# A change to a kernel

A Trainium2 kernel in raw Bass. Each change is traced through the code before it is run; then its result is given, and at the end why.

## The inputs

From the reference program:

~~~python
D_MODEL = 1024
BATCH = 1
SEQ = 1024
DEPTH = 1
D_MIX = D_MODEL
ATTN_WIDTH = D_MIX // 2
CONV_WIDTH = D_MIX - ATTN_WIDTH
DV = 128
N_ATTN_HEADS = ATTN_WIDTH // DV
DK = DV // 2
ROT_DIM = DK // 4
ROPE_THETA = 500000.0
Q_COLS = N_ATTN_HEADS * 2 * DK
K_COLS = N_ATTN_HEADS * 2 * DK
V_COLS = N_ATTN_HEADS * DV
IN_COLS = Q_COLS + K_COLS + V_COLS + 3 * CONV_WIDTH
CONV_K = 3
Q_BLOCK = 128
NORM_EPS = 1e-6
N_GROUPS = 4
EXPERTS_PER_GROUP = 8
N_EXPERTS = N_GROUPS * EXPERTS_PER_GROUP
TOP_K = 2
D_FF_EXPERT = D_MODEL // 2
MOE_BLOCK = 256
kernel_name = "hymba_diffattn_shortconv_hiermoe"
_drawn_inputs = setup_inputs
def setup_inputs(seed: int = 0) -> dict:
    key = jax.random.key(seed)
    ks = jax.random.split(key, 24)
    f32 = jnp.float32
    def nrm(k, shape, scale):
        return jax.random.normal(k, shape, f32) * scale
    def gain(k, shape):
        return 1.0 + 0.02 * jax.random.normal(k, shape, f32)
    x = jax.random.normal(ks[0], (BATCH, SEQ, D_MODEL), f32)
    offsets = jax.random.randint(ks[1], (BATCH, 1), 0, 1024, dtype=jnp.int32)
    positions = (offsets + jnp.arange(SEQ, dtype=jnp.int32)[None, :]).astype(jnp.int32)
    return {
        "x": x,
        "positions": positions,
        "attn_norm_gain": gain(ks[2], (DEPTH, D_MODEL)),
        "w_in": nrm(ks[3], (DEPTH, D_MODEL, IN_COLS), D_MODEL ** -0.5),
        "q_norm_gain": gain(ks[4], (DEPTH, DK)),
        "k_norm_gain": gain(ks[5], (DEPTH, DK)),
        "lambda_q1": nrm(ks[6], (DEPTH, DK), 0.1),
        "lambda_k1": nrm(ks[7], (DEPTH, DK), 0.1),
        "lambda_q2": nrm(ks[8], (DEPTH, DK), 0.1),
        "lambda_k2": nrm(ks[9], (DEPTH, DK), 0.1),
        "subln_gain": gain(ks[10], (DEPTH, DV)),
        "conv_w": nrm(ks[11], (DEPTH, CONV_K, CONV_WIDTH), CONV_K ** -0.5),
        "conv_out_gain": gain(ks[12], (DEPTH, CONV_WIDTH)),
        "w_out": nrm(ks[13], (DEPTH, D_MIX, D_MODEL), D_MIX ** -0.5),
        "ffn_norm_gain": gain(ks[14], (DEPTH, D_MODEL)),
        "w_group_router": nrm(ks[15], (DEPTH, D_MODEL, N_GROUPS), D_MODEL ** -0.5),
        "w_expert_router": nrm(ks[16], (DEPTH, N_GROUPS, D_MODEL, EXPERTS_PER_GROUP), D_MODEL ** -0.5),
        "w_gate": nrm(ks[17], (DEPTH, N_EXPERTS, D_MODEL, D_FF_EXPERT), D_MODEL ** -0.5),
        "w_up": nrm(ks[18], (DEPTH, N_EXPERTS, D_MODEL, D_FF_EXPERT), D_MODEL ** -0.5),
        "w_down": nrm(ks[19], (DEPTH, N_EXPERTS, D_FF_EXPERT, D_MODEL), D_FF_EXPERT ** -0.5),
    }
def setup_inputs(seed=0):
    import zlib
    import numpy as np
    out = dict(_drawn_inputs(seed))
    spreads = {}
    factors = {'q_norm_gain': 3.172,
     'k_norm_gain': 3.496,
     'lambda_q1': 2.882,
     'lambda_k2': 6.07,
     'subln_gain': 11.991,
     'conv_out_gain': 10.747,
     'ffn_norm_gain': 6.108}
    for name, (base, spread) in spreads.items():
        noise = np.random.default_rng([zlib.crc32(name.encode()), seed]).standard_normal(out[name].shape)
        drawn = base * np.exp(spread * noise) if base else spread * noise
        out[name] = __import__('jax').numpy.asarray(drawn.astype(out[name].dtype))
    for name, factor in factors.items():
        out[name] = (out[name] * factor).astype(out[name].dtype)
    return out
~~~

## The kernel

This version passes the check below. Parts that the changes do not touch are left out, as marked.

~~~python
from contextlib import ExitStack
import concourse.bass as bass
from concourse import mybir
F32 = mybir.dt.float32
F32R = mybir.dt.float32r
BF16 = mybir.dt.bfloat16
U32 = mybir.dt.uint32
I32 = mybir.dt.int32
ALU = mybir.AluOpType
ACT = mybir.ActivationFunctionType
AX = mybir.AxisListType
P = 128
# ... lines 13 to 37 left out
MASKED = -1e30
SLOTS = 96
MORE = (T - 1) // SLOTS
SPARE = (T * TOP_K - E) // SLOTS
BLOCKS = E + SPARE
NO_TOKEN = T
KB = 1024
RING = 15
HI = 4
def tile_order():
    order = []
    for e in range(E):
        order += [(e, q) for q in range(4)]
        order += [(e - 1, q) for q in (4, 5)] if e >= 1 else []
    return order + [(E - 1, q) for q in (4, 5)]
ORDER = tile_order()
PLACE = {tile: i for i, tile in enumerate(ORDER)}
class Shared:
    pass
class Order:
    def __init__(self, eng, sem):
        self.eng, self.sem, self.n, self.start, self.i, self.steps = eng, sem, 0, 0, None, 0
    def value(self, n):
        return self.start + n if self.i is None else self.i * self.steps + (self.start + n)
    def mark(self, ins):
        ins.then_inc(self.sem, 1)
        self.n += 1
        return self.n
    def wait(self, n):
        self.eng.wait_ge(self.sem, self.value(n))
    def then(self, ins):
        self.wait(self.mark(ins))
    def enter(self, i, steps):
        self.start, self.n, self.i, self.steps = self.start + self.n, 0, i, steps
    def leave(self, times):
        assert self.n == self.steps, (self.n, self.steps)
        self.start, self.n, self.i = self.start + times * self.steps, 0, None
def layer_kernel(nc, x, positions, attn_norm_gain, w_in, q_norm_gain, k_norm_gain, lambda_q1,
                 lambda_k1, lambda_q2, lambda_k2, subln_gain, conv_w, conv_out_gain, w_out,
                 ffn_norm_gain, w_group_router, w_expert_router, w_gate, w_up, w_down, out):
    ctx = ExitStack()
    with ctx:
        base = nc.sbuf_base
        slab = 207 * KB
        ctx.enter_context(nc.sbuf_tensor("slab", [P, slab], mybir.dt.uint8))
        base = -(-base // 32) * 32
        def at(name, kb, shape, dtype=F32):
            return nc.alloc_sbuf_tensor_at(name, shape, dtype, offset=base + int(kb * KB))
        ps = ctx.enter_context(nc.psum_tensor("banks", [P, 8, 512], F32))
        def sem(name):
            return ctx.enter_context(nc.semaphore(name))
        xn2_rows = nc.dram_tensor("xn2_rows", [T, D], F32, kind="Internal").ap()
# ... lines 90 to 97 stand in the diff
        sin2 = at("sin2", 2, [P, NT, ROT])
        qk_gain = at("qk_gain", 2.5, [P, 2, 2, DK])
        conv_taps = at("conv_taps", 3.5, [P, CT, 4])
        sub_gain = at("sub_gain", 3.625, [P, 1])
        neg_lam = at("neg_lam", 3.65625, [P, 1])
        neg_half = at("neg_half", 3.6875, [P, NT])
        ones_col = at("ones_col", 3.71875, [P, 1])
        eps_qk = at("eps_qk", 3.75, [P, NT])
        eps_o = at("eps_o", 3.78125, [P, 1])
        rstd_c = at("rstd_c", 4, [P, NT])
        pos_i = at("pos_i", 4.03125, [P, NT], I32)
        inv_var = at("inv_var", 4.03125, [P, NT])
        rstd_x = at("rstd_x", 4.0625, [P, NT])
        ss_x = at("ss_x", 4.09375, [P, NT])
        ang = at("ang", 4.125, [P, NT, 8])
        angc = at("angc", 4.375, [P, NT, 8])
        turns = at("turns", 4.625, [P, NT, 8])
        lam4 = at("lam4", 5, [P, 4, DK])
        lamt = at("lamt", 6, [P, DK])
        posf = at("posf", 6.25, [P, NT])
        freqs = at("freqs", 6.3125, [P, 8])
        lamd = at("lamd", 6.375, [P, 4])
        xT_hi = [at(f"xT_hi{h}", 8 + 32 * h, [P, KC, T // 2], F32R) for h in range(2)]
        xT_lo = [at(f"xT_lo{h}", 24 + 32 * h, [P, KC, T // 2], F32R) for h in range(2)]
        kvq = at("kvq", 72, [P, NT, 2048])
        kvq_r = at("kvq_r", 72, [P, NT, 2048], F32R)
        mixC = at("mixC", 136, [P, CT, T])
        x_stage = [at(f"x_stage{t}", 76 + 8 * (NT - 1 - t), [P, D]) for t in range(NT)]
        xn = [at(f"xn{b}", 72 + 8 * b, [P, D]) for b in range(2)]
        gain1_c = at("gain1_c", 3.8125, [P, KC])
        squares = at("squares", 96, [P, D])
        q_raw = at("q_raw", 152, [P, KC, 3, P])
        q_lo = at("q_lo", 152, [P, KC, 3 * P], F32R)
        q_hi = at("q_hi", 164, [P, KC, 3 * P], F32R)
        c_raw = [at(f"c_raw{b}", 176 + 4 * b, [P, KC, P]) for b in range(2)]
        c_lo = [at(f"c_lo{b}", 176 + 4 * b, [P, KC, P], F32R) for b in range(2)]
        c_hi = [at(f"c_hi{b}", 184 + 4 * b, [P, KC, P], F32R) for b in range(2)]
        c_sb = at("c_sb", 192, [P, 512])
        cu = at("cu", 194, [P, 514])
        conv_sq = at("conv_sq", 196.5, [P, T])
        bz_sq = at("bz_sq", 200.5, [P, 512])
        qk_scaled = at("qk_scaled", 202.5, [P, 4, DK])
        qk_sq = at("qk_sq", 203.5, [P, 4, DK])
        rot_a = at("rot_a", 204.5, [P, 4, ROT])
        rot_b = at("rot_b", 204.75, [P, 4, ROT])
        k_tm = [at(f"k_tm{b}", (205, 5)[b], [P, 2, 2, DK]) for b in range(2)]
        wo_hi = [at(f"wo_hi{n}", 40 - 32 * n, [P, CT, D], F32R) for n in range(2)]
        wo_lo = [at(f"wo_lo{n}", 56 - 32 * n, [P, CT, D], F32R) for n in range(2)]
        wo_raw = [at(f"wo_raw{n}", 56 - 32 * n, [P, CT, D]) for n in range(2)]
        probs = [at(f"probs{b}", 152 + 4 * b, [P, T]) for b in range(2)]
        probs1 = at("probs_m1", 160, [P, T])
        q_dup = [at(f"q_dup{b}", 1.5 + b, [P, 2, 2, DK]) for b in range(2)]
# ... lines 150 to 187 left out
        silu = at("silu", 190, [SLOTS, FF])
        y_sb = [at(f"y_sb{b}", 192 + 4 * b, [SLOTS, D]) for b in range(2)]
        table_i = at("table_i", 200, [SLOTS, BLOCKS], U32)
        table_w = at("table_w", 200.25, [SLOTS, BLOCKS])
        spare_xT = at("spare_xT", 168, [P, KC, SLOTS])
        spare_hT = at("spare_hT", 171, [P, FC, SLOTS])
        idx_spare = at("idx_spare", 200.5, [SLOTS, 1], U32)
        w_spare = at("w_spare", 200.53125, [SLOTS, 1])
        spare_n = at("spare_n", 200.5625, [P, 1], I32)
        spare_e = at("spare_e", 200.59375, [P, SPARE], I32)
        kept = [[4.0625, 5.0], [5.5, 6.5], [205.5625, 206.5]]
        hot = place(at, kept, "hot", [P, TOP_K, NT, E], BF16)
        iota_r = place(at, kept, "iota_r", [P, SLOTS])
        place_1 = place(at, kept, "place_1", [P, TOP_K, E])
        iota_f = place(at, kept, "iota_f", [P, E])
        key = place(at, kept, "key", [P, E])
        el = place(at, kept, "el", [P, E])
        cnt = place(at, kept, "cnt", [P, E])
        sum_a = place(at, kept, "sum_a", [P, E], BF16)
        weight = place(at, kept, "weight", [P, TOP_K, NT])
        slot = place(at, kept, "slot", [P, TOP_K, NT])
        tok = place(at, kept, "tok", [P, NT])
        group_max = place(at, kept, "group_max", [P, 1])
        low = place(at, kept, "low", [P, 1])
        top = place(at, kept, "top", [P, TOP_K])
        shifted_g = place(at, kept, "shifted_g", [P, GROUPS])
        outside = place(at, kept, "outside", [P, GROUPS])
        gate_sum = place(at, kept, "gate_sum", [P, NT])
        ratio_2 = place(at, kept, "ratio_2", [P, NT])
        gate_all = place(at, kept, "gate_all", [P, NT])
        gain2_c = place(at, kept, "gain2_c", [P, KC])
        iota_b = at("iota_b", 1.5, [P, SPARE])
        full = at("full", 1.625, [P, MORE])
        table_parts = sem("table_parts")
        table_summed = sem("table_summed")
        loaded = [sem(f"loaded{r}") for r in range(RING)]
        hi_ready = sem("hi_ready")
        lo_ready = sem("lo_ready")
        used = sem("used")
        def load_part(eng, e, q, buffer, done):
            if q < 4:
                rows_of = (w_gate, w_up)[q % 2][0, bass.ds(e, 1)].rearrange("a (p c) n -> p (a c) n", c=KC)
                eng.dma_start(buffer[:].rearrange("p (c n) -> p c n", c=4),
                              rows_of[:, 4 * (q // 2):4 * (q // 2) + 4, :]).then_inc(done, 16)
            else:
                rows_of = w_down[0, bass.ds(e, 1)].rearrange("a (p c) n -> p (a c) n", c=FC)
                eng.dma_start(buffer[:].rearrange("p (c n) -> p c n", c=2),
                              rows_of[:, 2 * (q - 4):2 * (q - 4) + 2, :]).then_inc(done, 16)
        def load_tile(eng, i):
            e, q = ORDER[i]
            load_part(eng, e, q, raw[i % RING], loaded[i % RING])
# ... lines 239 to 245 stand in the diff
        s.conv_w, s.conv_out_gain, s.w_out, s.ffn_norm_gain = conv_w, conv_out_gain, w_out, ffn_norm_gain
        s.w_group_router, s.w_expert_router, s.out_rows, s.xn2_rows = w_group_router, w_expert_router, out_rows, xn2_rows
        s.cos2, s.sin2, s.qk_gain, s.conv_taps, s.sub_gain = cos2, sin2, qk_gain, conv_taps, sub_gain
        s.neg_lam, s.neg_half, s.ones_col, s.eps_qk, s.eps_o = neg_lam, neg_half, ones_col, eps_qk, eps_o
        s.rstd_c, s.pos_i, s.rstd_x, s.ss_x, s.ang, s.angc = rstd_c, pos_i, rstd_x, ss_x, ang, angc
        s.turns, s.lam4, s.lamt, s.posf, s.freqs, s.lamd = turns, lam4, lamt, posf, freqs, lamd
        s.xT_hi, s.xT_lo, s.kvq, s.kvq_r, s.mixC = xT_hi, xT_lo, kvq, kvq_r, mixC
        s.x_stage, s.xn, s.gain1_c, s.squares = x_stage, xn, gain1_c, squares
        s.q_raw, s.q_lo, s.q_hi, s.c_raw, s.c_lo, s.c_hi = q_raw, q_lo, q_hi, c_raw, c_lo, c_hi
        s.c_sb, s.cu, s.conv_sq, s.bz_sq = c_sb, cu, conv_sq, bz_sq
        s.qk_scaled, s.qk_sq, s.rot_a, s.rot_b, s.k_tm = qk_scaled, qk_sq, rot_a, rot_b, k_tm
        s.wo_hi, s.wo_lo, s.wo_raw, s.probs, s.probs1, s.q_dup = wo_hi, wo_lo, wo_raw, probs, probs1, q_dup
        s.mapsT, s.qt_hi, s.qt_lo, s.ma_hi, s.ma_lo = mapsT, qt_hi, qt_lo, ma_hi, ma_lo
        s.mc_hi, s.mc_lo, s.h_sb, s.hn, s.hnT = mc_hi, mc_lo, h_sb, hn, hnT
        s.gain2, s.w_route, s.logits, s.o_sb, s.o_sq, s.inv_var = gain2, w_route, logits, o_sb, o_sq, inv_var
        s.qk_ss, s.qk_rstd, s.neg_max, s.sums, s.inv_sums = qk_ss, qk_rstd, neg_max, sums, inv_sums
        s.ratio, s.o_ss, s.o_rstd, s.h_ss, s.h_rstd = ratio, o_ss, o_rstd, h_ss, h_rstd
        s.load_tile, s.load_part = load_tile, load_part
        s.landed, s.used = landed, used
        s.at, s.in_slot, s.entry, s.places_a, s.chosen_a = at, in_slot, entry, places_a, chosen_a
        s.hot, s.place_1, s.iota_f, s.key, s.el, s.sum_a = hot, place_1, iota_f, key, el, sum_a
        s.iota_r, s.tok, s.weight, s.slot = iota_r, tok, weight, slot
        s.group_max, s.low, s.top, s.shifted_g, s.outside = group_max, low, top, shifted_g, outside
        s.gate_sum, s.ratio_2, s.gate_all, s.gain2_c = gate_sum, ratio_2, gate_all, gain2_c
        s.cnt, s.iota_b, s.full, s.rows = cnt, iota_b, full, rows
        s.hi_ready, s.w_lo, s.raw, s.w_hi, s.lo_ready = hi_ready, w_lo, raw, w_hi, lo_ready
        s.loaded, s.table_parts, s.table_summed, s.table_i = loaded, table_parts, table_summed, table_i
        s.table_w = table_w
        s.spare_n, s.spare_e, s.idx_spare = spare_n, spare_e, idx_spare
        s.w_spare, s.y_sb, s.hidT_hi, s.rT_hi, s.silu = w_spare, y_sb, hidT_hi, rT_hi, silu
        s.hidT_lo, s.rT_lo, s.hid, s.spare_xT = hidT_lo, rT_lo, hid, spare_xT
        s.spare_hT = spare_hT
        s.rows_in = [sem(f"rows_in{b}") for b in range(2)]
        x = experts(nc, sem, s)
# ... lines 280 to 286 stand in the diff
    taps_in = sem("taps_in")
    x_in = [sem(f"x_in{n}") for n in range(5)]
    qw_in = sem("qw_in")
    cw_in = [sem(f"cw_in{b}") for b in range(2)]
    wo_in = [sem(f"wo_in{n}") for n in range(2)]
    h_in = [sem(f"h_in{b}") for b in range(2)]
    gain2_in = sem("gain2_in")
    route_in = sem("route_in")
    h_stored = [sem(f"h_stored{b}") for b in range(2)]
    hn_stored = sem("hn_stored")
    consts = sem("consts")
    x_squared = sem("x_squared")
    x_rstd_ready = sem("x_rstd_ready")
    xn_ready = sem("xn_ready")
    xn_turned = sem("xn_turned")
    xhi_ready = sem("xhi_ready")
    xlo_ready = sem("xlo_ready")
    angles_ready = sem("angles_ready")
    sines_ready = sem("sines_ready")
    tables_ready = sem("tables_ready")
    lam_dots = sem("lam_dots")
    lam_exp = sem("lam_exp")
    q_hi_ready = sem("q_hi_ready")
    q_lo_ready = sem("q_lo_ready")
    c_hi_ready = sem("c_hi_ready")
    c_lo_ready = sem("c_lo_ready")
    projected = sem("projected")
    qk_squared = sem("qk_squared")
    v_copied = sem("v_copied")
    ss_ready = sem("ss_ready")
    qk_rstd_ready = sem("qk_rstd_ready")
    qk_read = sem("qk_read")
    rotated = sem("rotated")
    qk_done = sem("qk_done")
    k_turned = sem("k_turned")
    k_hi_ready = sem("k_hi_ready")
    k_ready = sem("k_ready")
    unit_done = sem("unit_done")
    c_copied = sem("c_copied")
    cu_ready = sem("cu_ready")
    bz_ready = sem("bz_ready")
    bz_squared = sem("bz_squared")
    sq_added = sem("sq_added")
    conv_summed = sem("conv_summed")
    conv_mean = sem("conv_mean")
    conv_rstd = sem("conv_rstd")
    q_doubled = sem("q_doubled")
    q_turned = sem("q_turned")
    qt_hi_ready = sem("qt_hi_ready")
    qt_ready = sem("qt_ready")
    scores = [sem(f"scores{m}") for m in range(2)]
    max_ready = [sem(f"max_ready{m}") for m in range(2)]
# ... lines 339 to 451 left out
    with nc.Block() as block:
# ... lines 453 to 544 left out
        def _(pool):
            own = Order(pool, pool_own)
            def rstd_x(t):
                pool.wait_ge(x_squared, t + 1)
                own.then(pool.tensor_scalar(s.ss_x[:, t:t + 1], s.ss_x[:, t:t + 1], 1.0 / D, EPS, ALU.mult, ALU.add))
                pool.tensor_tensor(s.rstd_x[:, t:t + 1], s.ss_x[:, t:t + 1], s.neg_half[:, t:t + 1], ALU.pow).then_inc(x_rstd_ready, 1)
            def rotate(p):
# ... lines 552 to 556 left out
                pool.wait_ge(rotated, p)
                own.mark(pool.tensor_tensor(s.rot_a[:], qk[:, :, 0:ROT],
                                            s.cos2[:, i:i + 1, :].to_broadcast([P, 4, ROT]), ALU.mult))
                own.mark(pool.tensor_tensor(s.rot_b[:, :, 0:half], qk[:, :, half:ROT],
                                            s.sin2[:, i:i + 1, 0:half].to_broadcast([P, 4, half]), ALU.mult))
                own.then(pool.tensor_tensor(s.rot_b[:, :, half:ROT], qk[:, :, 0:half],
                                            s.sin2[:, i:i + 1, half:ROT].to_broadcast([P, 4, half]), ALU.mult))
                pool.tensor_tensor(qk[:, :, 0:ROT], s.rot_a[:], s.rot_b[:], ALU.add).then_inc(rotated, 1)
            def rstd_qk(p):
                b = p % 2
                pool.wait_ge(ss_ready, p + 1)
                own.then(pool.tensor_tensor(s.qk_rstd[:, b, :], s.qk_ss[:, b, :], s.eps_qk[:, 0:4], ALU.add))
                pool.tensor_tensor(s.qk_rstd[:, b, :], s.qk_rstd[:, b, :], s.neg_half[:, 0:4], ALU.pow).then_inc(qk_rstd_ready, 1)
            def square_bz(n):
                m, _, half = unit(n)
                cols = half_cols(half)
                done = 2 * m + half + 1
                bz = s.mixC[:, m, cols]
                pool.wait_ge(bz_ready, done)
                if m == 0:
                    pool.tensor_tensor(s.conv_sq[:, cols], bz, bz, ALU.mult).then_inc(bz_squared, 1)
                else:
                    pool.wait_ge(sq_added, done - 3)
                    pool.tensor_tensor(s.bz_sq[:], bz, bz, ALU.mult).then_inc(bz_squared, 1)
                    pool.wait_ge(bz_squared, done)
                    pool.tensor_tensor(s.conv_sq[:, cols], s.conv_sq[:, cols], s.bz_sq[:], ALU.add).then_inc(sq_added, 1)
            def double_q(g):
                t, h = tile_head(g)
                if g < 2:
                    pool.wait_ge(rotated, PROJ)
                    pool.wait_ge(qk_read, PROJ)
                if g < HEADS * 2:
                    pool.wait_ge(qk_done, 2 * (NT * h + t) + 2)
                if g >= 2:
                    pool.wait_ge(q_turned, g - 1)
                pool.tensor_copy(s.q_dup[g % 2][:], q_of(t, h).unsqueeze(2).to_broadcast([P, 2, 2, DK])).then_inc(q_doubled, 1)
            def rstd_o(g):
                c = slice(g % 2, g % 2 + 1)
                pool.wait_ge(o_squared, g + 1)
                t = tile_head(g)[0]
                own.then(pool.tensor_scalar(s.o_rstd[:, c], s.o_ss[:, c], s.eps_o[:], s.inv_var[:, t:t + 1], ALU.add, ALU.mult))
                pool.tensor_tensor(s.o_rstd[:, c], s.o_rstd[:, c], s.neg_half[:, 0:1], ALU.pow).then_inc(o_rstd_ready, 1)
            def rstd_h(i):
                c = slice(i % 2, i % 2 + 1)
                pool.wait_ge(h_squared, i + 1)
                if i == NT - 1:
                    pool.wait_ge(h_squared, i + 2)
                    own.then(pool.tensor_tensor(s.h_ss[:, c], s.h_ss[:, c], s.h_ss[:, 1 - i % 2:2 - i % 2], ALU.add))
                own.then(pool.tensor_tensor(s.h_rstd[:, c], s.h_ss[:, c], s.eps_qk[:, 0:1], ALU.add))
                pool.tensor_tensor(s.h_rstd[:, c], s.h_rstd[:, c], s.neg_half[:, 0:1], ALU.pow).then_inc(h_rstd_ready, 1)
            own.mark(pool.memset(ident[:], 0.0))
# ... lines 608 to 620 stand in the diff
            pool.affine_select(out=s.before_b[:], in_=s.before_b[:], compare_op=ALU.is_gt, fill=0.0, base=0,
                               pattern=[[1, P]], channel_multiplier=-1).then_inc(consts, 1)
            own.mark(pool.memset(s.eps_o[:], EPS * DV))
            pool.memset(s.ones_col[:], 1.0).then_inc(consts, 1)
            own.then(pool.memset(s.ones_b[:], 1.0))
            rstd_x(4)
            rstd_x(5)
            for p in range(PROJ):
                rotate(p)
                rstd_qk(p)
                if p < 2:
                    rstd_x(6 + p)
                if p == PROJ - 1:
                    for g in range(4):
                        double_q(g)
                for n in units_after(p):
                    if unit(n)[1] == "b":
                        square_bz(n)
            def iota(out, pattern, base, per_partition=0):
                return pool.iota(out, pattern=pattern, base=base, channel_multiplier=per_partition,
                                 allow_small_or_imprecise_dtypes=True)
            def route_constants():
                own.then(iota(s.iota_f[:], [[1, E]], 0))
                pool.tensor_scalar(s.iota_f[:], s.iota_f[:], 1.0 / 64, None, ALU.mult).then_inc(route_consts, 1)
                for i in range(NT):
                    iota(s.tok[:, i:i + 1], [[0, 1]], TILES[i] * P - NO_TOKEN, 1).then_inc(route_consts, 1)
                iota(s.iota_r[:], [[1, SLOTS]], 0).then_inc(route_consts, 1)
                pool.wait_ge(route_in, 16 * (2 + GROUPS))
                pool.tensor_tensor(s.w_route[:], s.w_route[:], s.gain2_c[:].unsqueeze(2).to_broadcast([P, KC, GROUPS + E]),
                                   ALU.mult).then_inc(route_consts, 1)
            for g in range(SLOTS_2):
                if g == 2:
                    pool.wait_ge(conv_mean, 1)
                    pool.tensor_tensor(s.rstd_c[:], s.rstd_c[:], s.neg_half[:], ALU.pow).then_inc(conv_rstd, 1)
                if g >= 2:
                    rstd_o(g - 2)
                if 2 <= g and g + 2 < SLOTS_2:
                    double_q(g + 2)
                if turn_a_at(g) is not None:
                    rstd_h(turn_a_at(g))
                if g == 4:
                    route_constants()
            rstd_o(SLOTS_2 - 2)
            rstd_h(NT - 2)
            rstd_o(SLOTS_2 - 1)
            rstd_h(NT - 1)
            for n in range(2):
                q = slice(n * P // 2, (n + 1) * P // 2)
                hn = s.hn[:].rearrange("p c q -> p q c")[:, q, :]
                pool.wait_ge(last_scaled, n + 1)
                pool.wait_ge(gain2_in, 16)
# ... lines 672 to 923 left out
        def _(dve):
            own = Order(dve, dve_own)
            do = own.then
# ... lines 927 to 1050 left out
            def choose_group(i):
# ... lines 1052 to 1061 left out
                do(dve.tensor_scalar(s.outside[:], key[:, 0:GROUPS], low, MASKED, gt, mul))
# ... lines 1063 to 1070 left out
            def choose_second(i):
                do(dve.scalar_tensor_tensor(el[:], s.hot[:, 0, i, :], 2 * MASKED, el[:], mul, add))
# ... lines 1073 to 1083 left out
            def fill_entries(i0, i1):
                n = i1 - i0
                for k in range(TOP_K):
                    for j, values in enumerate((s.tok[:, i0:i1], s.weight[:, k, i0:i1])):
                        own.mark(dve.tensor_tensor(s.entry[k][:, i0:i1, j, :], s.hot[:, k, i0:i1, :],
# ... lines 1089 to 1100 left out
            def slots_first():
                for k in range(TOP_K):
                    own.mark(dve.tensor_tensor(s.in_slot[k][:, 0:FIRST, :], s.slot[:, k, 0:FIRST].unsqueeze(2).to_broadcast([P, FIRST, SLOTS]),
                                               s.iota_r[:].unsqueeze(1).to_broadcast([P, FIRST, SLOTS]), eq))
            def place_tile(i):
# ... lines 1106 to 1108 left out
                for k in range(TOP_K):
                    own.mark(dve.tensor_scalar(s.in_slot[k][:, i, :], s.iota_r[:], s.slot[:, k, i:i + 1], None, eq))
# ... lines 1111 to 1128 left out
            def finish_parts():
                own.wait(own.n)
# ... lines 1131 to 1139 left out
            for j in range(8):
                own.mark(dve.memset(s.freqs[:, j:j + 1], float(THETA) ** (-(2 * j) / ROT)))
# ... lines 1142 to 1180 left out
            own.mark(dve.tensor_scalar(s.sub_gain[:], s.sub_gain[:], (1.0 - LAMBDA_INIT) * DV ** 0.5, None, ALU.mult))
# ... lines 1182 to 1283 left out
            for i in range(AHEAD):
                split_lo(i)
            dve.wait_ge(route_consts, NT + 5)
            later.vector(dve)
            spare.vector(dve)
        @block.tensor
        def _(pe):
            def turn_x(t):
                a, _ = x_banks(t)
                pe.wait_ge(xn_ready, t + 1)
                if t >= 2:
                    pe.wait_ge(xlo_ready, t - 1 if t < 5 else t)
                for c in range(KC):
                    ins = pe.transpose(ps[:, a + c // 4, (c % 4) * P:(c % 4 + 1) * P], s.xn[t % 2][:, c * P:(c + 1) * P], ident[:])
                ins.then_inc(xn_turned, 1)
            def project(p):
                h, t = head_tile(p)
                hi, lo = tile_of(s.xT_hi, t), tile_of(s.xT_lo, t)
                if p < NT:
                    pe.wait_ge(xlo_ready, p + 1)
                if p >= 2:
                    pe.wait_ge(qk_read, p - 1)
                o = ps[:, p % 2, 0:3 * P]
                for c in range(KC):
                    if t == 0:
                        pe.wait_ge(q_lo_ready, KC * h + c + 1)
                    pe.matmul(o, hi[:, c, :], s.q_hi[:, c, :], start=(c == 0), stop=False)
                    pe.matmul(o, hi[:, c, :], s.q_lo[:, c, :], start=False, stop=False)
                    ins = pe.matmul(o, lo[:, c, :], s.q_hi[:, c, :], start=False, stop=(c == KC - 1))
                ins.then_inc(projected, 1)
            def multiply_unit(n, parts=(0, 1)):
                j, half = block_of(n), unit(n)[2]
                if n < 3:
                    pe.wait_ge(xlo_ready, 4 * half + 4)
                if n >= 2 and 0 in parts:
                    m, kind, h2 = unit(n - 2)
                    pe.wait_ge({"c": c_copied, "u": cu_ready, "b": bz_ready}[kind], 2 * m + h2 + 1)
                o, w_hi, w_lo = ps[:, 2 + n % 2, :], s.c_hi[j % 2], s.c_lo[j % 2]
                for c in [c for part in parts for c in range(part * KC // 2, (part + 1) * KC // 2)]:
                    pe.wait_ge(c_lo_ready, KC * j + c + 1)
                    pe.matmul(o, w_hi[:, c, :], s.xT_hi[half][:, c, :], start=(c == 0), stop=False)
                    pe.matmul(o, w_hi[:, c, :], s.xT_lo[half][:, c, :], start=False, stop=False)
                    ins = pe.matmul(o, w_lo[:, c, :], s.xT_hi[half][:, c, :], start=False, stop=(c == KC - 1))
                if 1 in parts:
                    ins.then_inc(unit_done, 1)
            def turn_k(p):
                pe.wait_ge(qk_done, 2 * p + 1)
                if p < 2:
                    pe.wait_ge(xlo_ready, 4)
                else:
                    pe.wait_ge(k_ready, p - 1)
                for m in range(2):
# ... lines 1336 to 1342 stand in the diff
                for t in range(NT):
                    ins = pe.matmul(ps[:, 1, t:t + 1], s.conv_sq[:, t * P:(t + 1) * P], s.ones_col[:], start=True, stop=True)
                ins.then_inc(conv_summed, 1)
            def turn_q(g):
                t, h = tile_head(g)
                pe.wait_ge(q_doubled, g + 1)
                if g == 0:
                    pe.wait_ge(xlo_ready, NT)
                else:
                    pe.wait_ge(qt_ready, g)
                for m in range(2):
                    ins = pe.transpose(ps[:, 5, 256 + m * P:256 + (m + 1) * P], s.q_dup[g % 2][:, m, :, :].rearrange("p e d -> p (e d)"), ident[:])
                ins.then_inc(q_turned, 1)
            def score(g, m):
                t, h = tile_head(g)
                pe.wait_ge(qt_ready, g + 1)
                if g < 2 * HEADS:
                    pe.wait_ge(k_ready, NT * h + t + 1)
                if g == 0:
                    pe.wait_ge(qk_read, PROJ - 1)
                    pe.wait_ge(bz_ready, 2 * CT - 1)
                else:
                    pe.wait_ge(exp_done[m], g)
                if g == HEADS:
                    pe.wait_ge(qk_read, PROJ)
                    pe.wait_ge(bz_ready, 2 * CT)
                    pe.wait_ge(conv_mean, 1)
                for j0 in range(0, t + 1, 4):
                    j1 = min(j0 + 4, t + 1)
                    o = ps[:, 2 * m + j0 // 4, 0:(j1 - j0) * P]
                    o3 = o.rearrange("p (j q) -> p j q", q=P)
# ... lines 1374 to 1380 stand in the diff
                t = tile_head(g)[0]
                if part == 0:
                    pe.wait_ge(mixed, g + 1)
                    if g >= 2:
                        pe.wait_ge(oT_ready, g - 1)
                    if g >= 1:
                        pe.wait_ge(mapsA_copied, g)
                        if wide_tiles(g - 1):
                            pe.wait_ge(mapsB_copied, wide_tiles(g - 1))
                    i = turn_b_at(g)
                    if i is not None:
                        pe.wait_ge(logits_copied, i + 1)
                else:
                    pe.wait_ge(mapsA_copied, g + 1)
                for j in range(4 * part, min(t + 1, 4 * part + 4)):
                    ins = pe.transpose(ps[:, 4, (j % 4) * P:(j % 4 + 1) * P], s.probs[g % 2][:, j * P:(j + 1) * P], ident[:])
                ins.then_inc(mapsB_turned if part else mapsA_turned, 1)
            def turn_o(g):
                pe.wait_ge(o_scaled, g + 1)
                if g < BEFORE_LAST:
                    pe.wait_ge(mapsA_copied, g + 2)
                    if wide_tiles(g + 1):
                        pe.wait_ge(mapsB_copied, wide_tiles(g + 1))
                if g == BEFORE_LAST:
                    pe.wait_ge(h_ready, 2 * NT - 2)
                    pe.wait_ge(hnT_copied, 2 * (NT - 2))
                pe.transpose(o_turned_at(g), s.o_sb[g % 2][:], ident[:]).then_inc(o_turned, 1)
            def weigh(g):
                t, h = tile_head(g)
                pe.wait_ge(mapsA_copied, g + 1)
                if t >= 4:
                    pe.wait_ge(mapsB_copied, wide_tiles(g))
                if g >= 1:
                    pe.wait_ge(o_scaled, g)
                pe.wait_ge(qt_ready, min(g + 3, SLOTS_2))
                for j in range(t + 1):
                    ins = pe.matmul(ps[:, 5, 0:DV], s.mapsT[:, j, :], v_of(t - j, h), start=(j == 0), stop=(j == t))
                ins.then_inc(pv_done, 1)
            def multiply_out(i, q):
                n, cols = q % 2, half_cols(q % 2)
                o = ps[:, 6 + n, :]
                if q == 0:
                    pe.wait_ge(mc_ready, i + 1)
                    if i == 0:
                        pe.wait_ge(wo_lo_ready, 4)
                        pe.wait_ge(k_ready, PROJ - 1)
                    else:
                        pe.wait_ge(h_ready, 2 * i - 1)
                if q == 1 and i == 0:
                    pe.wait_ge(k_ready, PROJ)
                if q == 1 and i >= 1:
                    pe.wait_ge(h_ready, 2 * i)
# ... lines 1433 to 1448 left out
            def turn_h(i, part):
                if i < NT - 2:
                    pe.wait_ge(h_ready, 2 * i + 2)
                    if part:
                        pe.wait_ge(hnT_copied, 2 * i + 1)
                else:
                    pe.wait_ge(h_ready, 2 * i + part + 1)
                    pe.wait_ge(exp_done[part], SLOTS_2)
                    if i == NT - 1:
                        pe.wait_ge(hnT_copied, 2 * i)
                for c in range(4):
                    ins = pe.transpose(ps[:, h_bank(i, part), c * P:(c + 1) * P], s.h_sb[i % 2][:, (4 * part + c) * P:(4 * part + c + 1) * P], ident[:])
                ins.then_inc(hn_turned, 1)
            def route_tile(i, g, parts=(0, 1)):
                if i == 0:
                    pe.wait_ge(route_consts, NT + 3)
                else:
                    pe.wait_ge(logits_copied, i)
                pe.wait_ge(hnT_copied, 2 * i + parts[-1] + 1)
                if i < NT - 2:
                    pe.wait_ge(oT_ready, g - 1)
                else:
                    pe.wait_ge(mapsA_copied, SLOTS_2)
                for c in [4 * part + c for part in parts for c in range(4)]:
                    ins = pe.matmul(ps[:, 4, 128:128 + GROUPS + E], s.hnT[:, c, :], s.w_route[:, c, :], start=(c == 0), stop=(c == KC - 1))
                if 1 in parts:
                    ins.then_inc(routed, 1)
            def count_first():
                pe.wait_ge(summed_a, 1)
                for i in range(FIRST):
                    for b in range(i + 1):
                        ins = pe.matmul(count_cols(i), s.before_b[:] if b == i else s.ones_b[:], s.chosen_a[:, b, :],
                                        start=(b == 0), stop=(b == i))
                ins.then_inc(counted, 1)
            def count_tile(i):
                pe.wait_ge(chosen, i + 1)
                o = count_cols(i)
                pe.matmul(o, s.ones_b[:], s.sum_a[:], start=True, stop=False)
                for b in range(FIRST, i):
                    for k in range(TOP_K):
                        pe.matmul(o, s.ones_b[:], s.hot[:, k, b, :], start=False, stop=False)
                for k in range(TOP_K):
                    ins = pe.matmul(o, s.before_b[:], s.hot[:, k, i, :], start=False, stop=(k == TOP_K - 1))
                ins.then_inc(counted, 1)
            def count_all():
                pe.matmul(ps[:, 1, CNT], s.ones_b[:], s.sum_a[:], start=True, stop=False)
                for b in range(FIRST, NT):
                    for k in range(TOP_K):
                        ins = pe.matmul(ps[:, 1, CNT], s.ones_b[:], s.hot[:, k, b, :], start=False, stop=(b == NT - 1 and k == TOP_K - 1))
                ins.then_inc(counted, 1)
            def sum_table(i0, i1):
                for i in range(i0, i1):
                    for k in range(TOP_K):
                        ins = pe.matmul(ps[0:SLOTS, 3, 0:2 * E], s.in_slot[k][:, i, :], s.entry[k][:, i, :, :].rearrange("p a b -> p (a b)"),
# ... lines 1503 to 1509 stand in the diff
            for p in range(PROJ):
                project(p)
                if p < 4:
                    turn_x(4 + p)
                if p >= 2:
                    turn_k(p - 2)
                for n in units_after(p) if p < PROJ - 1 else ():
                    multiply_unit(n)
            turn_k(PROJ - 2)
            multiply_unit(UNITS - 1, (0,))
            turn_q(0)
            multiply_unit(UNITS - 1, (1,))
            turn_k(PROJ - 1)
            turn_q(1)
            for g in range(SLOTS_2):
                score(g, 0)
                if g >= 1:
                    turn_maps(g - 1, 0)
                score(g, 1)
                if g >= 1 and tile_head(g - 1)[0] >= 4:
                    turn_maps(g - 1, 1)
                if g == SLOTS_2 - 2:
                    count_first()
                if turn_a_at(g) is not None:
                    turn_h(turn_a_at(g), 0)
                i, q = fill_at(g)
                if i is not None:
                    multiply_out(i, q)
                if g >= 2:
                    turn_o(g - 2)
                if g >= 1:
                    weigh(g - 1)
                if g == 1:
                    sum_conv()
                if g + 2 < SLOTS_2:
                    turn_q(g + 2)
                if turn_a_at(g) is not None:
                    turn_h(turn_a_at(g), 1)
                if turn_b_at(g) is not None:
                    route_tile(turn_b_at(g), g)
            multiply_out(NT - 1, 0)
            turn_maps(SLOTS_2 - 1, 0)
            turn_o(BEFORE_LAST)
            weigh(SLOTS_2 - 1)
            turn_h(NT - 2, 0)
            turn_h(NT - 2, 1)
            multiply_out(NT - 1, 1)
            turn_o(SLOTS_2 - 1)
            pe.wait_ge(counted, 1)
            count_tile(FIRST)
            route_tile(NT - 2, None)
# ... lines 1561 to 1581 left out
def place(at, rooms, name, shape, dtype=F32):
# ... lines 1583 to 1627 left out
def spare_choices(dve, do, s, x):
# ... lines 1629 to 1635 left out
    do(dve.tensor_tensor(x.beyond[:], col(flat(s.slot[:]), n, MORE), row(s.full[:], n, MORE), ALU.is_ge))
# ... lines 1637 to 1657 left out
def experts(nc, sem, s):
    ps = s.ps
# ... lines 1660 to 1760 left out
    def vector(dve):
        own = Order(dve, spare_steps)
# ... lines 1763 to 1782 left out
        for t in range(E):
            for p in range(6):
# ... lines 1785 to 1798 left out
                if p == 2 and t == SPARE_TURN:
                    spare_count(dve, own.then, s, sp_tab)
# ... lines 1801 to 1809 left out
    def tensor(pe):
        def turn_rows(e, n):
# ... lines 1812 to 1815 left out
            for c in range(KC // 2):
                ins = pe.transpose(ps[:, rows_bank(e, n), c * P:c * P + SLOTS], s.rows[e % 2][:, n * KC // 2 + c, :], s.ident[0:SLOTS, 0:SLOTS])
            ins.then_inc(rows_turned[n], 1)
        def turn_hid(e):
# ... lines 1820 to 1823 left out
            for c in range(FC):
                ins = pe.transpose(ps[:, 5, c * P:c * P + SLOTS], s.hid[e % 2][:, c, :], s.ident[0:SLOTS, 0:SLOTS])
# ... lines 1826 to 1888 left out
def spare_blocks(nc, sem, s, x):
    ps = s.ps
# ... lines 1891 to 1948 left out
    def vector(dve):
        own = Order(dve, x.steps)
        own.start = x.steps_done
        def tables():
            dve.wait_ge(x.scattered, E * 16)
            spare_places(dve, own.then, s, x)
            dve.sem_inc(spare_known, 1)
            spare_choices(dve, own.then, s, x)
            spare_parts(dve, own.then, s, x)
            dve.sem_inc(s.table_parts, 1)
            dve.wait_ge(s.table_summed, 2)
            spare_columns(dve, own.then, s, x)
# ... lines 1961 to 1978 left out
    def tensor(pe):
        def body(i):
            pe.wait_ge(spare_rows, i * 16 + 16)
            for c in range(KC):
                ins = pe.transpose(ps[:, 4 + c // 4, (c % 4) * P:(c % 4) * P + SLOTS], s.rows[0][:, c, :], s.ident[0:SLOTS, 0:SLOTS])
# ... lines 1984 to 1992 left out
            for c in range(FC):
                ins = pe.transpose(ps[:, 6, c * P:c * P + SLOTS], s.hid[0][:, c, :], s.ident[0:SLOTS, 0:SLOTS])
# ... lines 1995 to 2032 left out
~~~

## The check

Each version is built for the chip and then run in the instruction-level simulator with its race detector on. The run must end, and the outputs must be finite and agree with the reference within bounds. A version can fail by a data race, a semaphore race, a deadlock, NaN or inf, wrong values, a read of memory that it has not written, or a refusal by the build. The simulator fills memory that was never written with NaN and refuses most reads of bytes that still belong to an earlier tile.

## Change 1, to the kernel above

~~~diff
--- before.py
+++ after.py
@@ -90,8 +90,8 @@
         out_rows = out.rearrange("b t d -> (b t) d")
         x_rows = x.rearrange("b t d -> (b t) d")
         ident = at("ident", 0, [P, P])
-        ident_b = at("ident_b", 0.5, [P, P], BF16)
-        causal_b = at("causal_b", 0.75, [P, P], BF16)
+        ident_r = at("ident_r", 0, [P, P], F32R)
+        causal_r = at("causal_r", 0.5, [P, P], F32R)
         before_b = at("before_b", 1, [P, P], BF16)
         ones_b = at("ones_b", 1.25, [P, P], BF16)
         cos2 = at("cos2", 1.5, [P, NT, ROT])
@@ -239,7 +239,7 @@
         def landed(i):
             return 16 * (i // RING + 1)
         s = Shared()
-        s.ps, s.ident, s.ident_b, s.causal_b, s.before_b, s.ones_b = ps, ident, ident_b, causal_b, before_b, ones_b
+        s.ps, s.ident, s.ident_r, s.causal_r, s.before_b, s.ones_b = ps, ident, ident_r, causal_r, before_b, ones_b
         s.x_rows, s.positions, s.attn_norm_gain, s.w_in = x_rows, positions, attn_norm_gain, w_in
         s.q_norm_gain, s.k_norm_gain, s.subln_gain = q_norm_gain, k_norm_gain, subln_gain
         s.lambdas = (lambda_q1, lambda_k1, lambda_q2, lambda_k2)
@@ -280,7 +280,7 @@
         front(nc, sem, s, x, spare_blocks(nc, sem, s, x))
 def front(nc, sem, s, later, spare):
     ps = s.ps
-    ident, ident_b, causal_b = s.ident, s.ident_b, s.causal_b
+    ident, ident_r, causal_r = s.ident, s.ident_r, s.causal_r
     pos_in = sem("pos_in")
     gain1_in = sem("gain1_in")
     small_in = sem("small_in")
@@ -608,13 +608,10 @@
             own.then(pool.memset(s.neg_half[:], -0.5))
             pool.affine_select(out=ident[:], in_=ident[:], compare_op=ALU.not_equal, fill=1.0, base=0,
                                pattern=[[-1, P]], channel_multiplier=1).then_inc(consts, 1)
-            own.mark(pool.memset(ident_b[:], 0.0))
-            own.mark(pool.memset(causal_b[:], 0.0))
+            own.mark(pool.memset(causal_r[:].bitcast(F32), 0.0))
             own.mark(pool.memset(s.eps_qk[:], EPS))
             own.then(pool.memset(s.before_b[:], 1.0))
-            pool.affine_select(out=ident_b[:], in_=ident_b[:], compare_op=ALU.not_equal, fill=1.0, base=0,
-                               pattern=[[-1, P]], channel_multiplier=1).then_inc(consts, 1)
-            pool.affine_select(out=causal_b[:], in_=causal_b[:], compare_op=ALU.is_ge, fill=MASKED, base=0,
+            pool.affine_select(out=causal_r[:], in_=causal_r[:], compare_op=ALU.is_ge, fill=MASKED, base=0,
                                pattern=[[-1, P]], channel_multiplier=1).then_inc(consts, 1)
             for t in range(4):
                 rstd_x(t)
@@ -1336,7 +1333,7 @@
                     ins = pe.transpose(ps[:, 6 + p % 2, m * P:(m + 1) * P], s.k_tm[p % 2][:, m, :, :].rearrange("p e d -> p (e d)"), ident[:])
                 ins.then_inc(k_turned, 1)
             def sum_conv():
-                pe.wait_ge(consts, 5)
+                pe.wait_ge(consts, 4)
                 pe.wait_ge(bz_squared, 2 * CT)
                 pe.wait_ge(sq_added, 2 * CT - 2)
                 pe.wait_ge(qk_read, PROJ)
@@ -1374,7 +1371,7 @@
                     k = s.kvq_r[:, NT - 1 - t + j0:NT - 1 - t + j1, h * 256 + m * P:h * 256 + (m + 1) * P]
                     pe.matmul(o3, s.qt_hi[g % 2][:, m, :], k, start=True, stop=False)
                     if j0 == 0:
-                        pe.matmul(o[:, 0:P], ident_b[:], causal_b[:], start=False, stop=False, skip_group_check=True)
+                        pe.matmul(o[:, 0:P], ident_r[:], causal_r[:], start=False, stop=False, skip_group_check=True)
                     ins = pe.matmul(o3, s.qt_lo[g % 2][:, m, :], k, start=False, stop=True)
                 ins.then_inc(scores[m], 1)
             def turn_maps(g, part):
@@ -1503,7 +1500,7 @@
                                         start=(i == 0 and k == 0), stop=(i == NT - 1 and k == TOP_K - 1))
                 if i1 == NT:
                     ins.then_inc(s.table_summed, 1)
-            pe.wait_ge(consts, 3)
+            pe.wait_ge(consts, 2)
             for t in range(4):
                 turn_x(t)
             multiply_unit(0)
~~~

### Trace

1. Hunks in order.
   - Allocation: `ident_b` (0.5 KiB) and `causal_b` (0.75 KiB), both BF16, go. `ident_r` F32R comes in at offset 0 and `causal_r` F32R at 0.5.
   - `s = Shared()` line and `front`: the names are carried over.
   - Pool constants: the `ident_b` memset and select are removed with one `consts` increment. The `causal` memset goes through `.bitcast(F32)`, and its select writes F32R.
   - `sum_conv`: the wait on `consts` goes from 5 to 4.
   - `score`: the mask matmul takes `ident_r`, `causal_r` into banks 2m.
   - PE prologue: the wait on `consts` goes from 3 to 2.

2. Bytes. A [128,128] 4-byte tile takes 512 bytes per partition.
   - `ident` and `ident_r` both cover 0 to 512.
   - `causal_r` covers 512 to 1024, exactly the span that `ident_b` (512 to 768) and `causal_b` (768 to 1024) had.
   - `before_b` starts at 1024 and takes 256 bytes to 1280, where `ones_b` starts.
   - No printed tensor other than `ident` lies in 0 to 1024. The offsets are multiples of four, which suits a 4-byte operand. The total does not grow.

3. Does the PE see enough `consts` increments, and the right ones? The printed increments after the change are:
   - `ident` select, 1;
   - `causal_r` select, 2;
   - `before_b` select, 3;
   - `ones_col` memset, 4.

   The PE prologue waits for 2, which takes in the identity and the mask. `sum_conv` waits for 4, which takes in `ones_col`. Formerly the values were 1 identity, 2 `ident_b`, 3 `causal_b`, 4 `before_b`, 5 `ones_col`, so each wait moves down by the one removed increment. All four come from the one Pool queue, which the Trainium skill's PSUM page calls strict FIFO.

   Any wait on `consts` in the omitted lines cannot be checked. A leftover wait for 5 there would hang. The printed text holds only these two waits.

4. Is each Pool read ordered behind its writer across the Q7 cores? The Trainium skill's GPSIMD page warns that consecutive Pool instructions are not a barrier when one reads partitions that another core wrote.
   - `own.mark(pool.memset(causal_r[:].bitcast(F32), 0.0))` is followed by a mark on `eps_qk` and by `own.then(pool.memset(s.before_b[:], 1.0))`.
   - `mark` returns the running count and `then` waits for it. The removed mark lowers `self.n` by one, and the wait value falls with it because it is computed, not written as a constant.
   - So the `causal_r` select starts after its memset and after `before_b`'s.
   - The next select uses `before_b`, which is covered by that same wait.
   - The `ident` select stands before the hunk and follows `own.then(pool.memset(s.neg_half[:], -0.5))`, which also takes in the memset of `ident`.

   Later `own` waits all go through the same counter, so none keeps a stale number.

5. Who writes the bytes of `ident_r`? No instruction writes under that name. The bytes come from `pool.memset(ident[:], 0.0)` and the select with `fill=1.0`, both through `ident` as F32. Memory is therefore not NaN at the first `score`. The PE's prologue wait for 2 orders both of those writers before every PE read. No printed line rewrites bytes 0 to 512 later.

   The values are 0.0 and 1.0, which any reduced-mantissa form of float32 holds exactly, so the lack of a rounding write does no numerical harm. Whether the builder asks that an F32R operand be written by an instruction with F32R output, and whether it would look at addresses or names, is not stated in the Trainium skill. This remains open. The kernel already keeps F32 and F32R handles over the same bytes, such as `kvq` and `kvq_r`, `wo_raw` and `wo_lo`, but their writers are in left-out lines.

6. Is the `causal_r` write legal and right?
   - Pool writes SBUF, which it may. The output is F32R.
   - The input is zeros laid down as F32, and zero has the same bits in either dtype.
   - With base 0, pattern `[[-1, P]]` and multiplier 1, the condition is p - j >= 0. Partition p keeps 0 for j <= p and takes -1e30 for j > p. That is the same orientation as the BF16 version.
   - Partition 0 has 127 masked columns, partition 64 has 63, and partition 127 has none.
   - Rounding -1e30 to fewer mantissa bits leaves a value near -1e30, inside float32's range.

   Whether `affine_select` accepts F32R is left open by the Trainium skill.

7. The mask matmul in `score`. Take a tile with t = 0: j0 = 0, j1 = 1, and `o` is 128 columns in bank 2m.
   - The first matmul is `qt_hi` by `k` with `start=True`. The mask matmul adds on `o[:, 0:P]`, and `qt_lo` closes with `stop=True`.
   - The first matmul set the written bits on those columns, so the mask matmul accumulates.
   - identity.T @ causal gives row q the sum over p of I[p,q] times causal[p,j], which is causal[q,j]. Each sum has one product with 1.0, and the rest are 0 times a finite value, so no NaN arises.
   - For a middle tile, t = 3, `o` has 512 columns and the mask still covers only the first 128. Block j0 = 0 is the diagonal, since `k` starts at `NT - 1 - t`.
   - For t = 7, j0 = 4 goes to bank 2m+1 without a mask.

   None of this is altered except the dtype. The output stays at 128 fp32 columns in one bank.

8. Are the two operand dtypes paired? Both are F32R, the form that the surrounding `qt_hi` by `kvq_r` matmuls also use on the moving side. Both are [128,128] in SBUF with partitions from dim 0. The group used to mix BF16 products with F32R ones and is now uniform. Accumulation is fp32 in either case, so no PSUM rule moves. The PE keeps its issue order, and `ins.then_inc(scores[m], 1)` is still on the last matmul.

9. Races on the shared identity bytes. After its select `ident` is only read: by PE transposes as F32 and by `score` as F32R. These reads against reads, all by PE, need no order. After its select `causal_r` is read by PE alone in the printed lines, behind the prologue wait. A leftover use of `ident_b` or `causal_b` in the omitted lines would stop the build. None stands in the printed ones.

10. Weighing. Counts, spans, mask values and Pool ordering all close. The riskiest new access is the PE's read of `ident_r`, whose bytes are written only through `ident`. `pe.wait_ge(consts, 2)` together with the exact values 0 and 1 closes it for order and number. What remains is a builder rule on F32R producers or on `affine_select`'s dtype, and an unseen `consts` wait. The forecast is a pass, with a build refusal as the main alternative and a hang well behind it.

Verdict before the run: it passes the check (chance of passing: 71 in 100).

### Result

The version read memory that it had not written, or went out of bounds.

~~~text
RuntimeError: Attempt to read data for sbuf tensor ident_r_50 (id: 8) accessed memory that's potentially conflicting with
  - ident_49 (line 85, 
~~~

## Trying a fix

The message refuses a read made through `ident_r_50`, because its bytes conflict with `ident_49`; line 85, in the entry for `ident_49`, is the allocation inside `at`, and the text is cut after it. `ident_r = at("ident_r", 0, [P, P], F32R)` makes a second tensor over bytes 0 to 512. Pool's memset and select write those bytes only as `ident`, and `score` then reads them as `ident_r[:]`. Equal bits and the wait for 2 on `consts` do not change which tensor holds the bytes. The new allocation line sets this off. The repair must give writes and reads one tensor. A view of `ident` does so without claiming bytes in left-out allocations, and keeps the F32 transposes. Its select should write F32R, as the one for `causal_r` does.

~~~diff
--- before.py
+++ after.py
@@ -91,5 +91,5 @@
         x_rows = x.rearrange("b t d -> (b t) d")
         ident = at("ident", 0, [P, P])
-        ident_r = at("ident_r", 0, [P, P], F32R)
+        ident_r = ident[:].bitcast(F32R)
         causal_r = at("causal_r", 0.5, [P, P], F32R)
         before_b = at("before_b", 1, [P, P], BF16)
@@ -607,5 +607,5 @@
             own.mark(pool.memset(ident[:], 0.0))
             own.then(pool.memset(s.neg_half[:], -0.5))
-            pool.affine_select(out=ident[:], in_=ident[:], compare_op=ALU.not_equal, fill=1.0, base=0,
+            pool.affine_select(out=ident_r, in_=ident_r, compare_op=ALU.not_equal, fill=1.0, base=0,
                                pattern=[[-1, P]], channel_multiplier=1).then_inc(consts, 1)
             own.mark(pool.memset(causal_r[:].bitcast(F32), 0.0))
@@ -1372,5 +1372,5 @@
                     pe.matmul(o3, s.qt_hi[g % 2][:, m, :], k, start=True, stop=False)
                     if j0 == 0:
-                        pe.matmul(o[:, 0:P], ident_r[:], causal_r[:], start=False, stop=False, skip_group_check=True)
+                        pe.matmul(o[:, 0:P], ident_r, causal_r[:], start=False, stop=False, skip_group_check=True)
                     ins = pe.matmul(o3, s.qt_lo[g % 2][:, m, :], k, start=False, stop=True)
                 ins.then_inc(scores[m], 1)
~~~

Memset, select, transposes and mask matmul now all use tensor `ident`, so no read meets another tensor's bytes. The select has the form already used for `causal_r`: F32 zeros, then an F32R write, and 0 and 1 are exact. No byte span, increment or wait changes. The remaining risks are a dtype rule on the two views of one tensor and a later fault that the stopped run never reached; both look smaller than the fault cured. Chance of passing: 85 in 100.

The patched version passed the check.

The run confirms that the checker accepts the mask matmul once memset, select, transposes and that matmul all use tensor `ident`; the patched version was not run on a chip. The patch quiets the check: the bytes are still 0.0 and 1.0 at 0 to 512, under the same waits. It gives up only the separate `ident_r` allocation. The select's F32R output was never tested apart from the view, so its need is not proven.

## Why change 1 failed

The deciding rule comes from the check's text and the message: most reads of bytes last written through one tensor, a matmul operand's among them, are refused when made through another tensor allocated over them, whatever order the semaphores give; a view of the first tensor may read them. Before the change `score` read `ident_b` and `causal_b`, each filled by a memset and a select under its own name.

On a chip only the checker objects (not run): the reads are ordered, and 0.0 and 1.0 are exact in a reduced-mantissa float.

The trace in hindsight. Step 5 reached the place and went wrong. It wrote "No instruction writes under that name", then asked only whether the builder wants an F32R producer, and let the order and the exact values settle the read. It assumed that the simulator follows bytes and not tensors. The check's own sentence, that it refuses a read of bytes "that still belong to an earlier tile", was the warning to set beside that finding before the run.

The appeal to `kvq` and `kvq_r` was no support, as the step admitted that their writers are unseen. Step 9 repeated the gap by treating the shared bytes as read-only and needing nothing. Step 10 then called `pe.wait_ge(consts, 2)` the closing line, but a semaphore wait does not change which tensor wrote the bytes.

The counts of steps 3 and 4 and the spans of step 2 hold when recounted, and the patched version leaves them as they were.

To carry over. When a change adds a second tensor over bytes that another tensor fills, look for a write through the new name before its first read, or make the new name a view of the tensor that is filled. Ordered writers and right values alone do not satisfy this simulator.
